# A change to a kernel

A Trainium2 kernel in raw Bass. Each change is traced through the code before it is run; then its result is given, and at the end why.

## The inputs

From the reference program:

~~~python
D_MODEL = 2048
BATCH = 1
SEQ = 256
DEPTH = 1
HG_HEADS = 8
HG_KDIM = 128
HG_VDIM = 128
HG_QF = HG_HEADS * HG_KDIM
HG_WIDTH = HG_HEADS * HG_VDIM
HG_CHUNK = 64
AT_HEADS = 16
AT_KV_HEADS = 2
AT_HEAD_DIM = 64
AT_GROUP = AT_HEADS // AT_KV_HEADS
AT_WIDTH = AT_HEADS * AT_HEAD_DIM
AT_KV_WIDTH = AT_KV_HEADS * AT_HEAD_DIM
WINDOW = 128
BLOCK = 128
D_FF = 4 * D_MODEL
EPS = 1e-6
SPLIT_SIZES = (HG_QF, HG_QF, HG_WIDTH, HG_WIDTH, AT_WIDTH, AT_KV_WIDTH, AT_KV_WIDTH, D_MODEL, D_MODEL)
D_IN = sum(SPLIT_SIZES)
N_DIFF_HEADS = 8
DIFF_QK_DIM = 64
DIFF_V_DIM = 2 * DIFF_QK_DIM
N_DSA_HEADS = 8
DSA_HEAD_DIM = 128
N_IDX_HEADS = 16
IDX_DIM = 64
INDEX_TOPK = 256
D_FF_2 = ((8 * D_MODEL // 3 + 255) // 256) * 256
ROPE_THETA = 500000.0
ROPE_FRACTION = 4
Q_BLOCK = 128
ADA_CHUNKS = 6
RMS_EPS = 1e-6
DIFF_Q = N_DIFF_HEADS * 2 * DIFF_QK_DIM
DIFF_K = N_DIFF_HEADS * 2 * DIFF_QK_DIM
DIFF_V = N_DIFF_HEADS * DIFF_V_DIM
DSA_Q = N_DSA_HEADS * DSA_HEAD_DIM
IDX_K = IDX_DIM
def setup_inputs(seed=0):
    out = dict(first_inputs(seed))
    for name, value in second_inputs(seed + 1).items():
        if name != "x":
            out[name + "_2"] = value
    return out
def setup_inputs(seed=0):
    import zlib
    import numpy as np
    out = dict(_drawn_inputs(seed))
    spreads = {}
    factors = {'q_norm': 3.48,
     'k_norm': 3.366,
     'sinks': 6.792,
     'g_attn_pre_2': 3.259,
     'g_attn_post_2': 4.676,
     'g_ffn_pre_2': 3.479,
     'g_ffn_post_2': 4.841,
     'lambda_q1_2': 64.0,
     'lambda_k1_2': 200.0,
     'lambda_q2_2': 4.103,
     'g_diff_sub_2': 5.543}
    for name, (base, spread) in spreads.items():
        noise = np.random.default_rng([zlib.crc32(name.encode()), seed]).standard_normal(out[name].shape)
        drawn = base * np.exp(spread * noise) if base else spread * noise
        out[name] = __import__('jax').numpy.asarray(drawn.astype(out[name].dtype))
    for name, factor in factors.items():
        out[name] = (out[name] * factor).astype(out[name].dtype)
    return out
~~~

## The kernel

This version passes the check below. Parts that the changes do not touch are left out, as marked.

~~~python
from contextlib import ExitStack
import numpy as np
import concourse.bass as bass
from concourse import mybir
F32 = mybir.dt.float32
F32R = mybir.dt.float32r
I32 = mybir.dt.int32
ACT = mybir.ActivationFunctionType
ALU = mybir.AluOpType
AX = mybir.AxisListType
P = 128
T = 256
D = 2048
ND = D // P
EPS = 1e-6
NEG = -1e30
TAKEN = -3e38
TOPK = 64
SC = 3 * P
QT = (slice(0, P), slice(P, SC))
# ... lines 21 to 30 left out
        self.panel = before.panel + sum(before.steps) if before else 0
        self.step = before.step + len(before.steps) if before else 0
        self.steps = steps
L1 = Layer(None, [4] * 11)
LGY = Layer(L1, [4, 2] * 8)
L4 = Layer(LGY, [4] * 4)
LF1 = Layer(L4, [4] * 32)
L7 = Layer(LF1, [4] * 11)
L8 = Layer(L7, [4] * 4)
LF2 = Layer(L8, ([4] * 12) * 2 + [4] * 6 + [3] * 4)
# ... lines 41 to 47 stand in the diff
N_SMALL = 10
def build(nc, x, norm_mix, w_in, lb_logits, hg_norm, q_norm, k_norm, sinks, w_hg_out, w_at_out,
          w_out, norm_ffn, w_up, w_down, c_2, positions_2, w_ada_2, b_ada_2, g_attn_pre_2,
# ... lines 51 to 55 left out
    with ctx:
        base = 16512
        def at(name, shape, dt, kb):
            return nc.alloc_sbuf_tensor_at(name, shape, dt, offset=base + int(kb * 1024))
# ... lines 60 to 64 left out
        ada_w = at("ada_w", [P, 2, 1024], F32, 112)
        ada_acc = at("ada_acc", [P, 1024], F32, 120)
# ... lines 67 to 72 left out
        oat = at("oat", [P, 8, 2 * T], F32R, 140)
# ... lines 74 to 82 stand in the diff
        ident = at("ident", [P, P], F32, 199)
# ... lines 84 to 86 left out
        ones = at("ones", [P, P], F32, 200)
# ... lines 88 to 91 left out
        cols = at("cols", [P, NCOL + 96], F32, 203.5)
# ... lines 93 to 100 stand in the diff
        eps = sm_cols[:, 32:33]
# ... lines 102 to 146 left out
        ps = ctx.enter_context(nc.psum_tensor("ps", [P, 8, 512], F32))
        sems = {}
        def sem(name):
            if name not in sems:
                sems[name] = ctx.enter_context(nc.semaphore(name))
            return sems[name]
# ... lines 153 to 155 left out
        ada_loaded = [sem(f"ada_loaded{i}") for i in range(4)]
        ada_used, ada_summed, ada_read = sem("ada_used"), sem("ada_summed"), sem("ada_read")
# ... lines 158 to 165 left out
        def _(sp):
            slots = raw[:].rearrange("p s (k n) -> p s k n", k=KT_PANEL)
            def load(p, slot, parts):
                sp.wait_ge(wl_ready, 2 * p + 2)
# ... lines 170 to 185 stand in the diff
            for k in range(4):
                load(40 + k, k, [(0, 256, ks(win, k)[:, :, 5120:5376])])
            whg, wat = (kview(w).rearrange("p k (c n) -> p k c n", n=256) for w in (w_hg_out, w_at_out))
            for i in range(2):
                for s in range(4):
                    n0 = 1024 * i + 256 * s
                    for k in range(4):
                        load(LGY.panel + 24 * i + 6 * s + k, (6 * s + k) % 4,
                             [(0, 256, ks(win, k)[:, :, bass.ds(n0 + G_HG, 256)]),
                              (256, 256, ks(win, k)[:, :, bass.ds(n0 + G_AT, 256)])])
                    for k in range(2):
# ... lines 197 to 258 stand in the diff
                    load(tail + 4 * s + k, k, [(0, 256, ks(wg, k)[:, :, 4096 + 256 * s:4352 + 256 * s]),
# ... lines 260 to 265 left out
            for q in range(4):
                sp.wait_ge(sem("out_rows"), 2 * q + 2)
                sp.dma_start(out_v[:, :, 512 * q:512 * q + 512], xout[:, :, 512 * q:512 * q + 512]
                             ).then_inc(sem("out_stored"), 16)
            sp.wait_ge(sem("out_stored"), 64)
        def feat(i):
            return cols[:, i:i + 1]
        norms = [
            (xt, 0, cols[:, C_NFFN:C_NFFN + ND], None),
            (xt, 0, a1, mod[:, 0:ND]),
            (z, 0, ga, None),
            (xt, 0, a2, mod[:, 48:48 + ND]),
# ... lines 278 to 283 stand in the diff
        MIXED_EARLY = (range(0, 4), range(4, 8), range(8, 11), range(11, 14))
        FILL_MIX, FILL_MIXED, FILL_FFN, FILL_A, FILL_ATT, FILL_F = range(6)
# ... lines 286 to 301 left out
        SWA = dict(groups=4, sm=smw1, pt=pt1, outs=4, tiles=2, free="out_lo", steps=9, s=vsems("swa"),
# ... lines 303 to 305 left out
                   src=lambda o: o,
                   out=lambda g, o: ps[half(o), 4 + o // 2, 0:T])
        DIFF = dict(groups=4, sm=smw2, pt=pt2, outs=2, tiles=2, free="out_hi", steps=8, s=vsems("diff"),
# ... lines 309 to 311 left out
                    src=lambda o: 2 * o,
                    out=lambda g, o: ps[:, 4 + o, 0:T])
        DSA = dict(groups=2, sm=smw2, pt=pt2, outs=4, tiles=4, free="out_hi", steps=8, s=vsems("dsa"),
# ... lines 315 to 317 left out
                   src=lambda o: o,
                   out=lambda g, o: ps[:, 4 + o, 0:T])
        def bank(t, n):
# ... lines 321 to 330 stand in the diff
                    if split is not None:
                        pe.wait_ge(split[0], split[1] + 2 * h + 2)
                    pe.wait_ge(wl_ready, 2 * (p + dp) + h + 9)
                    for n, (c0, m) in enumerate(tiles):
                        b = bank(t, n)
                        for kk in range(2):
                            k = 2 * h + kk
                            end = k == 4 * panels - 1
                            x2 = rhs(n, k)
                            w0 = 512 * kk + c0
                            nc.tensor.matmul(ps[0:m, b, :], wh[:, slot, w0:w0 + m], x2, start=k == 0, stop=False)
                            mm = nc.tensor.matmul(ps[0:m, b, 0:T], wl[:, slot, w0:w0 + m], x2[:, 0:T],
                                                  start=False, stop=end)
# ... lines 344 to 351 stand in the diff
                pe.wait_ge(tile_summed, 4 * (t + dt) + 4)
                pe.wait_ge(ada_used, 16 * chunk + 20)
                for j in range(8):
                    mm = nc.tensor.matmul(ps[:, bank(t, 0), j:j + 1], ada_acc[:, j * P:(j + 1) * P], ones[:, 0:1],
                                          start=True, stop=True)
                mm.then_inc(ada_summed, 1)
            FULL = [(0, P), (P, P), (2 * P, P), (3 * P, P)]
            def from_hs(n, k):
# ... lines 360 to 362 left out
            def norm_sums(k, t):
                if k in AT_ONCE:
# ... lines 365 to 371 stand in the diff
                    pe.wait_ge(tile_summed, 4 * t + 4)
                    pe.wait_ge(sem("squares_folded"), 2 * AHEAD.index(k) + 2)
                    for j in range(2):
# ... lines 375 to 381 stand in the diff
                for n in ns:
# ... lines 383 to 399 left out
            def attention(v, first=None):
# ... lines 401 to 409 left out
                def turn(g):
# ... lines 411 to 413 left out
                    for o in range(outs):
                        src = sm[:, g % 2, v["src"](o), :]
# ... lines 416 to 466 left out
            pe.wait_ge(sem("hs_lo"), 8)
            for s in range(2):
# ... lines 469 to 475 stand in the diff
                step(4 * s, 0, s, 0, FULL, from_hs)
# ... lines 477 to 547 left out
            attention(SWA)
# ... lines 549 to 564 stand in the diff
            def ffn_chunk(c, first=False):
                for s in range(4):
# ... lines 567 to 587 stand in the diff
                                 start=True, stop=True).then_inc(sem("rope_turned"), 1)
            def rope_turns(s):
                pe.wait_ge(tile_summed, 4 * (L7.step + s + 1) + 4)
                for j, r in enumerate(ropes_of(s)):
                    rope_turn(r, bank(L7.step + s + 1, 1 + j))
            for s in ROPE_STEPS:
# ... lines 594 to 600 stand in the diff
# ... lines 601 to 631 left out
            def diff_norms():
                pe.wait_ge(DIFF["s"]["out_hi"], 8)
                pair_sums(PN_DIFF, 4)
# ... lines 635 to 641 stand in the diff
            norm_sums(NORM_MIXED, LF2.step)
# ... lines 643 to 656 stand in the diff
                step(LF2.panel + 120 + 3 * s, 0, LF2.step + 30 + s, 0, FULL, from_ff, panels=3,
                     split=(ff2_lo, 32) if s == 0 else None)
            norm_sums(NORM_FF, LF2.step + 34)
# ... lines 660 to 667 left out
        def _(act):
            def feed(h, dp):
# ... lines 670 to 672 left out
                if q == 0:
                    act.wait_ge(raw_loaded[slot], PANEL_INC * (h // 8 + 1) + PANEL_INC // 4 * dp)
# ... lines 675 to 677 left out
            def copy_halves(t, dt, p_end, dp, widths=(P, P, P, P)):
                last = len(widths) - 1
                for n, m in enumerate(widths):
                    if n < last:
                        act.wait_ge(tile_done, 3 * (t + dt) + n + 1)
                    else:
                        act.wait_ge(half_used, 2 * (p_end + dp) + 4)
# ... lines 685 to 687 left out
            def square(k, j, ready, n):
                src, first, _, _ = norms[k]
                act.wait_ge(ready, n)
                if j >= 2:
                    if k in AT_ONCE:
                        act.wait_ge(sem("squares_read"), 4 * AT_ONCE.index(k) + j - 1)
# ... lines 694 to 700 stand in the diff
                    act.wait_ge(sem("squares_read"), 4 * AT_ONCE.index(k) + 4)
                else:
                    act.wait_ge(sem("norm_summed"), AHEAD.index(k) + 1)
                nc.scalar.activation(rstd[:, 0, :], ps[:, bank(t, 0), 0:T], ACT.Sqrt, bias=eps, scale=1.0 / D
                                     ).then_inc(sem("rooted"), 1)
            def gain(k, j):
                if k not in RESIDUAL:
                    return
                src, first, col, _ = norms[k]
# ... lines 710 to 774 left out
                    for t in range(v["tiles"]):
# ... lines 776 to 847 left out
            def two_steps(lay, i):
                for s in range(2):
                    p, t = lay.panel + 4 * s, lay.step + s
# ... lines 851 to 857 stand in the diff
# ... lines 858 to 862 left out
            def func(t0, fn, steps):
                act.wait_ge(tile_summed, 4 * steps + 8)
# ... lines 865 to 914 left out
            def gates_and_outputs(s, i):
                p, t = LGY.panel + 6 * s, LGY.step + 2 * s
                for h in range(8):
                    feed(2 * p + h + 4, 12 * i)
                copy_halves(t, 4 * i, p + 4, 12 * i)
                for n in range(4):
                    act.wait_ge(tile_summed, 4 * (t + 4 * i) + n + 9)
                    nc.scalar.activation(gt[:, n, :], ts[:, n, :], ACT.Sigmoid).then_inc(sem("gate_ready"), 1)
                for h in range(4):
                    feed(2 * p + 12 + h, 12 * i)
                    if s == 7:
                        mixed_high(MIXED_EARLY[h])
                copy_halves(t + 1, 4 * i, p + 6, 12 * i)
            def mixed_high(tiles):
# ... lines 929 to 935 stand in the diff
                gates_and_outputs(s, 0)
            mixed_high(range(14, ND))
            last_steps(L4.panel, L4.step, NORM_FFN, sem("xt_updated"), 0)
# ... lines 939 to 950 left out
            def down(c):
                for s in range(4, 8):
                    p, t = LF1.panel + 4 * s, LF1.step + s
                    for h in range(8):
                        feed(2 * p + h + 4, 32 * c)
# ... lines 956 to 969 stand in the diff
                    feed(2 * (L7.panel + 4 * s) + h + 4, 0)
                copy_halves(L7.step + s, 0, L7.panel + 4 * s + 4, 0, widths=(P,) * 4 if s < 10 else (P, P, 80))
            keys_out(Z_IK, 1, 2)
            act.dma_start(mask[:], k_causal).then_inc(sem("causal_loaded"), 16)
            act.wait_ge(ada_read, 10)
# ... lines 975 to 1006 left out
            def gated(p, dp, t, dt, u):
                for h in range(8):
                    feed(2 * p + h + 4, dp)
                copy_halves(t, dt, p + 4, dp)
                for n in range(2):
                    act.wait_ge(tile_summed, 4 * (t + dt) + n + 9)
                    nc.scalar.activation(gt[:, n, :], ts[:, n, :], ACT.Silu).then_inc(sem("silu_ready"), 1)
# ... lines 1014 to 1020 stand in the diff
                        gated(p, 48 * c, t, 12 * c, (16 * c, 2 * s, 2 * s))
# ... lines 1022 to 1027 left out
            last_steps(LF2.panel + 120, LF2.step + 30, NORM_FF, sem("ff_added"), 32, halves=6)
# ... lines 1029 to 1034 left out
        def _(dve):
            chain = [0]
            def link(ins):
                chain[0] += 1
                ins.then_inc(sem("dve_chain"), 1)
                dve.wait_ge(sem("dve_chain"), chain[0])
                return ins
            def feed(h, dp):
                if h >= N_HALVES:
                    return
                slot, q = (h // 2) % RAW_SLOTS, h % 2
# ... lines 1046 to 1051 stand in the diff
                                        ).then_inc(tile_summed, inc)
            def summed(t, dt, n):
                dve.wait_ge(tile_summed, 4 * (t + dt) + n + 9)
            def fold(k, j):
# ... lines 1056 to 1061 stand in the diff
                for j in tiles:
                    dve.wait_ge(sem("hs_hi"), ND * FILL_FFN + j + 1)
                    nc.vector.scalar_tensor_tensor(out=hs[:, j, T:2 * T], in0=xt[:, j, :],
                                                   scalar=cols[:, C_NFFN + j:C_NFFN + j + 1], in1=hs[:, j, 0:T],
                                                   op0=ALU.mult, op1=ALU.subtract).then_inc(sem("hs_lo"), 1)
# ... lines 1067 to 1078 left out
                dve.wait_ge(sem("rooted"), k + 1)
# ... lines 1080 to 1083 left out
                                        ).then_inc(sem("hs_lo"), 1)
            def norm_fill(k, fill):
                src, first, gain, _ = norms[k]
# ... lines 1087 to 1090 left out
                            dve.wait_ge(sem("hs_lo"), ND * fill + j - 3)
# ... lines 1092 to 1096 left out
            def norm_residual(k):
                src, first, _, _ = norms[k]
# ... lines 1099 to 1122 left out
            def attention(v, low=None, between=None, first=None):
                s, sm, outs = v["s"], v["sm"], v["outs"]
                def mask_and_max(g):
# ... lines 1126 to 1128 left out
                    for m in range(4):
                        dve.wait_ge(s["scored"], 4 * g + m + 1)
                        dst = sm[:, b, m, :]
                        if v is SWA:
                            slope = float(np.float32(2.0) ** np.float32(-8.0 * (4 * g + m + 1) / 16))
                            ins = nc.vector.scalar_tensor_tensor(out=dst, in0=mask[:], scalar=-slope, in1=ps[:, m, 0:SC],
# ... lines 1135 to 1183 left out
                    for t in range(v["tiles"]):
                        i = v["tiles"] * g + t
# ... lines 1186 to 1224 left out
                                               op0=ALU.mult, op1=ALU.subtract).then_inc(sem("hs_lo"), 1)
# ... lines 1226 to 1277 left out
            def two_steps(lay, i, finish):
                for s in range(2):
                    p, t = lay.panel + 4 * s, lay.step + s
# ... lines 1281 to 1287 stand in the diff
            def hg_shift(lo, n):
# ... lines 1289 to 1339 left out
            for i in range(10):
# ... lines 1341 to 1350 left out
                if 1 <= i <= 8:
                    h = i - 1
                    dve.wait_ge(sem("hg_kv"), 2 * h + 2)
                    for c in range(3):
                        kv = ps[:, 4 + h % 2, c * P:(c + 1) * P]
                        if c == 0:
                            ins = nc.vector.tensor_copy(st[:, h % 2, 0, :], kv)
                        else:
                            dve.wait_ge(sem("hg_state"), 3 * h + c)
                            ins = nc.vector.scalar_tensor_tensor(
                                out=st[:, h % 2, c, :], in0=st[:, h % 2, c - 1, :],
                                scalar=dl[:, h % 4, c:c + 1], in1=kv, op0=ALU.mult, op1=ALU.add)
                        ins.then_inc(sem("hg_state"), 1)
# ... lines 1364 to 1376 left out
            for h in range(8):
                dve.wait_ge(sem("ohg_hi"), h + 1)
# ... lines 1379 to 1406 stand in the diff
                    if s == 7 and h >= 8:
                        mixed_low(MIXED_EARLY[h - 8])
                dve.wait_ge(sem("gate_ready"), 8 * i + 4 * s + 4)
                for n in range(4):
                    total(t + 1, 4 * i, n, ts[:, n, :])
                for n in range(4):
                    summed(t + 1, 4 * i, n)
                    nc.vector.tensor_tensor(ts[:, n, :], ts[:, n, :], gt[:, n, :], ALU.mult
                                            ).then_inc(sem("gated"), 1)
                for n in range(2):
                    dve.wait_ge(sem("gated"), 8 * i + 4 * s + n + 3)
                    nc.vector.tensor_tensor(z[:, 4 * i + 2 * s + n + Z_MIX, :], ts[:, n, :], ts[:, 2 + n, :],
                                            ALU.add).then_inc(sem("mixture"), 1)
            def mixed_low(tiles):
                for j in tiles:
# ... lines 1422 to 1428 stand in the diff
                gates_and_outputs(s, 0)
            mixed_low(range(14, ND))
            dve.wait_ge(sem("xt_reloaded"), 16)
            def to_x(i, s, t):
                for n in range(4):
                    total(t, 2 * i, n, ts[:, n, :])
                for n in range(4):
                    summed(t, 2 * i, n)
                    x1 = xt[:, 8 * i + 4 * s + n, :]
                    nc.vector.tensor_tensor(x1, x1, ts[:, n, :], ALU.add).then_inc(sem("xt_updated"), 1)
            last_steps(L4.panel, NORM_FFN, lambda s: to_x(0, s, L4.step + s))
            def ffn_steps(c, steps, first=False):
                for s in steps:
# ... lines 1442 to 1454 stand in the diff
                    if s < 4:
# ... lines 1456 to 1465 left out
                        for n in range(4):
                            dve.wait_ge(sem("ff_hi"), 16 * c + u + n + 1)
                            nc.vector.tensor_tensor(ff[:, u + n, T:2 * T], ts[:, n, :], ff[:, u + n, 0:T],
                                                    ALU.subtract).then_inc(sem("ff_lo"), 1)
                    else:
                        for n in range(4):
                            summed(t, 8 * c, n)
# ... lines 1473 to 1479 stand in the diff
                link(nc.vector.scalar_tensor_tensor(out=dst, in0=mod[:, m0:m0 + ND], scalar=one,
                                                    in1=cols[:, c0:c0 + ND], op0=ALU.add, op1=ALU.mult))
            dve.wait_ge(ada_read, 4)
            modulate(a1, 16, C_GAPRE, 1.0)
            norm_fill(NORM_A, FILL_A)
# ... lines 1485 to 1494 stand in the diff
                dve.wait_ge(sem("rope_turned"), r + 1)
# ... lines 1496 to 1504 left out
            def rope_add(r):
                t0, n, _ = ropes[r]
                dve.wait_ge(sem("rope_cos"), r + 1)
                nc.vector.tensor_tensor(z[:, t0:t0 + n, :], z[:, t0:t0 + n, :], ts[:, 2 * (r % 2):2 * (r % 2) + n, :],
                                        ALU.add).then_inc(sem("rope_done"), 1)
# ... lines 1510 to 1540 left out
            def pick(g):
                n = 8 * g
                for _ in range(TOPK // 8 // 4):
                    for find in (True, False):
                        for qt in range(2):
                            if n >= 2:
                                dve.wait_ge(picked, n - 1)
                            if find:
                                ins = nc.vector.max(m8[:, qt, :], sc[:, QT[qt]])
                            else:
                                ins = nc.vector.match_replace(sc[:, QT[qt]], m8[:, qt, :], sc[:, QT[qt]], TAKEN)
# ... lines 1552 to 1564 left out
            for j in range(ND):
                dve.wait_ge(sem("hs_hi"), ND * FILL_ATT + j + 1)
                nc.vector.tensor_tensor(hs[:, j, T:2 * T], z[:, Z_DV + j, :], hs[:, j, 0:T], ALU.subtract
                                        ).then_inc(sem("hs_lo"), 1)
            last_steps(L8.panel, NORM_MIXED, lambda s: to_z(0, s, L8.step + s))
# ... lines 1570 to 1580 stand in the diff
                    dve.wait_ge(sem("silu_ready"), u[0] + u[1] + n + 1)
                    summed(t, dt, 2 + n)
                    nc.vector.tensor_tensor(ts[:, 2 + n, :], ts[:, 2 + n, :], gt[:, n, :], ALU.mult
                                            ).then_inc(sem("ff2_value"), 1)
                for n in range(2):
                    dve.wait_ge(sem("ff2_hi"), u[0] + u[1] + n + 1)
                    nc.vector.tensor_tensor(ff[:, u[2] + n, T:2 * T], ts[:, 2 + n, :], ff[:, u[2] + n, 0:T],
                                            ALU.subtract).then_inc(sem("ff2_lo"), 1)
            def accumulate(t, dt, s):
                for n in range(4):
                    total(t, dt, n, ts[:, n, :])
                for n in range(4):
# ... lines 1593 to 1610 stand in the diff
            for s in range(6):
                gated(LF2.panel + 96 + 4 * s, 0, LF2.step + 24 + s, 0, (32, 2 * s, 2 * s))
            last_steps(LF2.panel + 120, NORM_FF, lambda s: accumulate(LF2.step + 30 + s, 0, s), halves=6)
# ... lines 1614 to 1664 left out
~~~

## The check

Each version is built for the chip and then run in the instruction-level simulator with its race detector on. The run must end, and the outputs must be finite and agree with the reference within bounds. A version can fail by a data race, a semaphore race, a deadlock, NaN or inf, wrong values, a read of memory that it has not written, or a refusal by the build. The simulator fills memory that was never written with NaN and refuses most reads of bytes that still belong to an earlier tile.

## Change 1, to the kernel above

~~~diff
--- before.py
+++ after.py
@@ -41,7 +41,26 @@
 N_PANELS = LF2.panel + sum(LF2.steps)
 N_HALVES = 2 * N_PANELS
 WH_SLOTS = 4
-ADA_HALVES = [{0: 0, 2: 1, 5: 2, 7: 3}, {0: 4, 2: 5, 5: 6, 7: 7}, {0: 8, 2: 9, 5: 10, 7: 11}, {0: 12, 1: 13, 2: 14, 3: 15}]
+ADA_STEPS = ([LGY.panel + 6 * s for s in range(4, 8)] + [L4.panel + 4 * s for s in range(4)]
+             + [LF1.panel + 4 * s for s in range(32)] + [LF2.panel + 4 * s for s in range(1, 9)])
+ADA_PLACES = [(-1, 6)] + [(s, h) for s in range(3) for h in (0, 2, 4, 6)] + [(2, 7), (3, 0), (3, 1)]
+ADA_SUMS, ADA_CLOSES = 3, 5
+def ada_half(chunk, step, h):
+    first = ADA_STEPS[4 * chunk] if step < 0 else ADA_STEPS[4 * chunk + step]
+    if step < 0:
+        first -= 6 if chunk == 0 else 4
+    return 2 * first + h
+ADA_ADDED = {ada_half(m, *ADA_PLACES[k]): 16 * m + k for m in range(12) for k in range(16)}
+ADA_LAST = LF2.panel + 5
+ADA_LOADED = {ADA_LAST: [160, 161, 162, 163]}
+for at_half, n in ADA_ADDED.items():
+    if n + 4 < 160 or 164 <= n + 4 < 192:
+        ADA_LOADED.setdefault((at_half + 4) // 2, []).append(n + 4)
+ADA_SUMMED = {ada_half(m, 3, ADA_SUMS): m for m in range(12)}
+ADA_CLOSED = {ada_half(m, 3, ADA_CLOSES): m for m in range(12)}
+ADA_BEFORE = {ADA_STEPS[4 * m + 3] + 4: m for m in range(12)}
+ADA_BANKS = ([LGY.step + 15, L4.step + 4] + [LF1.step + 4 * m + 4 for m in range(8)]
+             + [LF2.step + 5, LF2.step + 9])
 RAW_SLOTS = 4
 PANEL_INC = 64
 N_VECTORS = 15
@@ -74,9 +93,9 @@
         te = at("te", [P, 4, T], F32, 172)
         ts = at("ts", [P, 4, T], F32, 176)
         gt = at("gt", [P, 4, T], F32, 180)
-        sq = at("sq", [P, 2, 4, T], F32, 184)
-        ada_more1 = at("ada_more1", [P, 2, 1024], F32, 184)
-        ada_more2 = at("ada_more2", [P, 2, 1024], F32, 156)
+        sq_first = at("sq_first", [P, 2, 4, T], F32, 156)
+        sq_last = at("sq_last", [P, 2, 4, T], F32, 184)
+        ada_more = at("ada_more", [P, 2, 1024], F32, 184)
         mask = at("mask", [P, SC], F32, 192)
         trig = at("trig", [P, 2, 2, T], F32, 194)
         rot = at("rot", [P, 2, P], F32, 198)
@@ -93,8 +112,7 @@
         mod = at("mod", [P, 96], F32, 204.5)
         sm_cols = at("sm_cols", [P, 256], F32, 205)
         lam_in = at("lam_in", [P, 4, 64], F32, 206)
-        ada_ring1 = [ada_w[:, 0, :], ada_w[:, 1, :], ada_more1[:, 0, :], ada_more1[:, 1, :]]
-        ada_ring2 = [ada_w[:, 0, :], ada_w[:, 1, :], ada_more2[:, 0, :], ada_more2[:, 1, :]]
+        ada_ring = [ada_w[:, 0, :], ada_w[:, 1, :], ada_more[:, 0, :], ada_more[:, 1, :]]
         bada = cols[:, NCOL:NCOL + 96]
         csil = sm_cols[:, 0:16]
         lbc, omlb = sm_cols[:, 16:24], sm_cols[:, 24:32]
@@ -170,16 +188,21 @@
                 for n, (c0, width, src) in enumerate(parts):
                     inc = 16 if n < len(parts) - 1 else PANEL_INC - 16 * n
                     sp.dma_start(slots[:, slot, :, c0:c0 + width], src).then_inc(raw_loaded[slot], inc)
+                if p == ADA_LAST:
+                    sp.wait_ge(sem("squares_read"), 4)
+                for n in ADA_LOADED.get(p, []):
+                    ada_load(n)
             def ks(v, k):
                 return v[:, KT_PANEL * k:KT_PANEL * (k + 1)]
-            def ada_load(chunk, k, ring):
-                sp.wait_ge(ada_used, 16 * chunk + k + 1)
-                sp.dma_start(ring[k % 4], w_ada_2[0, k * P:(k + 1) * P, bass.ds(1024 * chunk, 1024)]
+            def ada_load(n):
+                chunk, k = n // 16, n % 16
+                sp.wait_ge(ada_used, n + 1)
+                sp.dma_start(ada_ring[k % 4], w_ada_2[0, k * P:(k + 1) * P, 1024 * chunk:1024 * chunk + 1024]
                              ).then_inc(ada_loaded[k % 4], 16)
             for t in range(2):
                 sp.dma_start(xin[:, t, :], x[0, t * P:(t + 1) * P, :]).then_inc(x_loaded[t], 16)
             sp.wait_ge(vectors_loaded, 16 * N_VECTORS)
-            with sp.Fori(0, 5) as i:
+            for i in range(0, 5):
                 for s in range(2):
                     for k in range(4):
                         load(8 * i + 4 * s + k, k, [(0, 512, win[:, 4 * k:4 * k + 4, bass.ds(1024 * i + 512 * s, 512)])])
@@ -197,62 +220,48 @@
                         load(LGY.panel + 24 * i + 6 * s + 4 + k, (6 * s + 4 + k) % 4,
                              [(0, 256, ks(whg, k)[:, :, bass.ds(4 * i + s, 1), :].rearrange("p k c n -> p k (c n)")),
                               (256, 256, ks(wat, k)[:, :, bass.ds(4 * i + s, 1), :].rearrange("p k c n -> p k (c n)"))])
-                    if (i, s) == (0, 3):
+                    if (i, s) == (0, 1):
                         sp.wait_ge(sem("swa_out_lo"), 8)
-                    if 3 <= 4 * i + s < 7:
-                        for k in range(4):
-                            ada_load(0, 4 * (4 * i + s - 3) + k, ada_ring1)
+                        for n in range(4):
+                            ada_load(n)
             sp.wait_ge(sem("swa_out_lo"), 8)
             sp.dma_start(xt[:].rearrange("p j t -> p (j t)"), xt_spill).then_inc(sem("xt_reloaded"), 16)
             def plain(lay, w, steps):
-                with sp.Fori(0, steps // 2) as i:
+                for i in range(0, steps // 2):
                     for s in range(2):
                         for k in range(4):
                             load(lay + 8 * i + 4 * s + k, k,
                                  [(0, 512, w[:, 4 * k:4 * k + 4, bass.ds(1024 * i + 512 * s, 512)])])
             plain(L4.panel, kview(w_out), 4)
-            sp.wait_ge(sem("hs_lo"), 2 * ND)
             wup = kview(w_up)
             wdn = w_down[0].rearrange("(k p) n -> p k n", p=P)
-            with sp.Fori(0, 4) as c:
+            for c in range(0, 4):
                 for s in range(4):
                     for k in range(4):
                         load(LF1.panel + 32 * c + 4 * s + k, k,
                              [(0, 512, ks(wup, k)[:, :, bass.ds(2048 * c + 512 * s, 512)])])
-                        ada_load(2 * c + 1, 4 * s + k, ada_ring2)
                 for s in range(4):
                     for k in range(4):
                         load(LF1.panel + 32 * c + 16 + 4 * s + k, k,
                              [(0, 512, wdn[:, bass.ds(16 * c + 4 * k, 4), 512 * s:512 * s + 512])])
-                        ada_load(2 * c + 2, 4 * s + k, ada_ring2)
             for s in range(10):
                 for k in range(4):
                     load(L7.panel + 4 * s + k, k, [(0, 512, ks(win2, k)[:, :, 512 * s:512 * s + 512])])
-                    if (s, k) == (2, 0):
-                        sp.wait_ge(sem("rooted"), 2)
-                    if 2 <= s <= 5:
-                        ada_load(9, 4 * (s - 2) + k, ada_ring1)
             for k in range(4):
                 load(L7.panel + 40 + k, k, [(0, 336, ks(win2, k)[:, :, 5120:5456])])
             plain(L8.panel, kview(w_o_2), 4)
             wg, wu = kview(w_gate_2), kview(w_up_2)
             wd2 = w_down_2[0].rearrange("(k p) n -> p k n", p=P)
-            with sp.Fori(0, 2) as c:
+            for c in range(0, 2):
                 for s in range(8):
                     for k in range(4):
                         load(LF2.panel + 48 * c + 4 * s + k, k,
                              [(0, 256, ks(wg, k)[:, :, bass.ds(2048 * c + 256 * s, 256)]),
                               (256, 256, ks(wu, k)[:, :, bass.ds(2048 * c + 256 * s, 256)])])
-                        if s and k < 2:
-                            if (s, k) == (1, 0):
-                                sp.wait_ge(sem("squares_read"), 4)
-                            ada_load(c + 10, 2 * s - 2 + k, ada_ring1)
                 for s in range(4):
                     for k in range(4):
                         load(LF2.panel + 48 * c + 32 + 4 * s + k, k,
                              [(0, 512, wd2[:, bass.ds(16 * c + 4 * k, 4), 512 * s:512 * s + 512])])
-                        if s == 0 and k < 2:
-                            ada_load(c + 10, 14 + k, ada_ring1)
             tail = LF2.panel + 96
             for s in range(6):
                 for k in range(4):
@@ -278,6 +287,8 @@
             (z, Z_FF2, gf, None),
         ]
         NORM_FFN, NORM_A, NORM_MIXED, NORM_F, NORM_FF = range(5)
+        def squares_of(k):
+            return sq_first if k in (NORM_FFN, NORM_A) else sq_last
         AT_ONCE = [NORM_F]
         RESIDUAL = [NORM_MIXED, NORM_FF]
         AHEAD = [NORM_FFN, NORM_A, NORM_MIXED, NORM_FF]
@@ -321,10 +332,10 @@
             return 4 * (t % 2) + n
         @block.tensor
         def _(pe):
-            def step(p, dp, t, dt, tiles, rhs, panels=4, split=None, ada=None, ada_at=5, ada_before=None, between=None):
-                if ada_before is not None:
-                    pe.wait_ge(ada_read, ada_before)
+            def step(p, dp, t, dt, tiles, rhs, panels=4, split=None, between=None):
                 pe.wait_ge(tile_summed, 4 * (t + dt) + 4)
+                if p + dp in ADA_BEFORE:
+                    pe.wait_ge(ada_read, ADA_BEFORE[p + dp] + 1)
                 last = len(tiles) - 1
                 for h in range(2 * panels):
                     slot = (2 * p + h) % WH_SLOTS
@@ -344,8 +355,8 @@
                         if h == 2 * panels - 1 and n < last:
                             mm.then_inc(tile_done, 1 if n < last - 1 else 4 - last)
                     mm.then_inc(half_used, 1)
-                    if ada is not None and h == ada_at:
-                        ada_sums(ada, t + 1, dt)
+                    if 2 * (p + dp) + h in ADA_SUMMED:
+                        ada_sums(ADA_SUMMED[2 * (p + dp) + h], t + 1, dt)
                     if between is not None and h == panels - 1:
                         between()
             def ada_sums(chunk, t, dt):
@@ -365,7 +376,7 @@
                     for j in range(4):
                         pe.wait_ge(sem("squared"), 4 * k + j + 1)
                         for i in range(4):
-                            mm = nc.tensor.matmul(ps[:, bank(t, 0), 0:T], ones[:], sq[:, j % 2, i, :],
+                            mm = nc.tensor.matmul(ps[:, bank(t, 0), 0:T], ones[:], sq_last[:, j % 2, i, :],
                                                   start=(j == 0 and i == 0), stop=(j == 3 and i == 3))
                         mm.then_inc(sem("squares_read"), 1)
                 else:
@@ -375,7 +386,7 @@
                         if j:
                             pe.wait_ge(sem("squared"), 4 * k + 4)
                         for i in range(4):
-                            mm = nc.tensor.matmul(ps[:, bank(t, 0), 0:T], ones[:], sq[:, j, i, :],
+                            mm = nc.tensor.matmul(ps[:, bank(t, 0), 0:T], ones[:], squares_of(k)[:, j, i, :],
                                                   start=(j == 0 and i == 0), stop=(j == 1 and i == 3))
                     mm.then_inc(sem("norm_summed"), 1)
             def pair_sums(ns, b):
@@ -469,7 +480,7 @@
                 if s:
                     pe.wait_ge(sem("hs_lo"), ND)
                 step(4 * s, 0, s, 0, FULL, from_hs, split=(sem("hs_lo"), 0) if s == 0 else None)
-            with pe.Fori(1, 3) as i:
+            for i in range(1, 3):
                 for s in range(2):
                     step(4 * s, 8 * i, s, 2 * i, FULL, from_hs)
             for s in range(6, 10):
@@ -549,16 +560,15 @@
             pe.wait_ge(SWA["s"]["out_lo"], 8)
             def from_heads(n, k):
                 return (ohg if n < 2 else oat)[:, k, :]
-            def gates_and_outputs(s, i, ada=None, ada_before=None):
+            def gates_and_outputs(s, i):
                 p, t = LGY.panel + 6 * s, LGY.step + 2 * s
-                step(p, 12 * i, t, 4 * i, FULL, from_hs, ada_before=ada_before)
-                step(p + 4, 12 * i, t + 1, 4 * i, FULL, from_heads, panels=2, ada=ada, ada_at=1)
-            with pe.Fori(0, 2) as i:
+                step(p, 12 * i, t, 4 * i, FULL, from_hs)
+                step(p + 4, 12 * i, t + 1, 4 * i, FULL, from_heads, panels=2)
+            for i in range(0, 2):
                 for s in range(2):
                     gates_and_outputs(s, i)
             for s in range(4, 8):
-                gates_and_outputs(s, 0, ada=0 if s == 7 else None)
-            pe.wait_ge(ada_read, 1)
+                gates_and_outputs(s, 0)
             for s in range(4):
                 step(L4.panel + 4 * s, 0, L4.step + s, 0, FULL, from_hs,
                      split=(sem("hs_lo"), ND * FILL_MIXED) if s == 0 else None)
@@ -567,21 +577,19 @@
                     if first and s == 1:
                         pe.wait_ge(sem("rooted"), NORM_FFN + 1)
                     step(LF1.panel + 4 * s, 32 * c, LF1.step + s, 8 * c, FULL, from_hs,
-                         ada=2 * c + 1 if s == 3 else None,
                          split=(sem("hs_lo"), ND * FILL_FFN) if first and s == 0 else None,
                          between=(lambda: norm_sums(NORM_FFN, LF1.step + 1)) if first and s == 0 else None)
                 for s in range(4):
                     step(LF1.panel + 16 + 4 * s, 32 * c, LF1.step + 4 + s, 8 * c, FULL, from_ff,
-                         split=(sem("ff_lo"), 16 * c) if s == 0 else None,
-                         ada=2 * c + 2 if s == 3 else None, ada_before=2 * c + 2 if s == 0 else None)
-                pe.wait_ge(ada_read, 2 * c + 3)
+                         split=(sem("ff_lo"), 16 * c) if s == 0 else None)
             ffn_chunk(0, first=True)
-            with pe.Fori(1, 4) as c:
+            for c in range(1, 4):
                 ffn_chunk(c)
+            pe.wait_ge(ada_read, 10)
             norm_sums(NORM_A, L7.step)
             for s in range(6):
                 step(L7.panel + 4 * s, 0, L7.step + s, 0, FULL, from_hs,
-                     split=(sem("hs_lo"), ND * FILL_A) if s == 0 else None, ada=9 if s == 5 else None)
+                     split=(sem("hs_lo"), ND * FILL_A) if s == 0 else None)
             def rope_turn(r, b):
                 t0, n, w = ropes[r]
                 nc.tensor.matmul(ps[:, b, 0:n * T], rot[:, w, :], z[:, t0:t0 + n, :].rearrange("p a t -> p (a t)"),
@@ -594,7 +602,6 @@
                 if s > 6:
                     pe.wait_ge(sem("rope_sin"), 3 * (s - 6))
                 step(L7.panel + 4 * s, 0, L7.step + s, 0, FULL if s < 10 else FULL[:2] + [(2 * P, 80)], from_hs,
-                     ada_before=10 if s == 6 else None,
                      between=lambda s=s: rope_turns(s))
             pe.wait_ge(tile_summed, 4 * L8.step + 8)
             nc.tensor.matmul(ps[:, 7, 0:T], dup[0:64, 0, :], z[0:64, Z_IKW, :], start=True, stop=True
@@ -635,7 +642,7 @@
                 pe.wait_ge(sem("spread_loaded"), 32)
                 pair_spreads(PN_DIFF, (4, 5, 6, 7))
             attention(DSA, first=diff_norms)
-            with pe.Fori(0, 2) as i:
+            for i in range(0, 2):
                 for s in range(2):
                     step(L8.panel + 4 * s, 8 * i, L8.step + s, 2 * i, FULL, from_hs,
                          split=(sem("hs_lo"), ND * FILL_ATT) if s == 0 else None)
@@ -643,14 +650,13 @@
             pe.wait_ge(sem("rooted"), NORM_MIXED + 1)
             norm_sums(NORM_F, LF2.step)
             ff2_lo = sem("ff2_lo")
-            with pe.Fori(0, 2) as c:
+            for c in range(0, 2):
                 for s in range(8):
                     step(LF2.panel + 4 * s, 48 * c, LF2.step + s, 12 * c, FULL, from_hs,
                          split=(sem("hs_lo"), ND * FILL_F) if s == 0 else None)
                 for s in range(4):
                     step(LF2.panel + 32 + 4 * s, 48 * c, LF2.step + 8 + s, 12 * c, FULL, from_ff,
-                         split=(ff2_lo, 16 * c) if s == 0 else None, ada=c + 10 if s == 1 else None,
-                         ada_before=c + 11 if s == 2 else None)
+                         split=(ff2_lo, 16 * c) if s == 0 else None)
             for s in range(6):
                 step(LF2.panel + 96 + 4 * s, 0, LF2.step + 24 + s, 0, FULL, from_hs)
             for s in range(4):
@@ -694,7 +700,7 @@
                     else:
                         act.wait_ge(sem("squares_folded"), 2 * AHEAD.index(k) + j - 1)
                 buf = j % 2 if k in AT_ONCE else min(j, 1)
-                nc.scalar.activation(sq[:, buf, :, :], src[:, first + 4 * j:first + 4 * j + 4, :], ACT.Square
+                nc.scalar.activation(squares_of(k)[:, buf, :, :], src[:, first + 4 * j:first + 4 * j + 4, :], ACT.Square
                                      ).then_inc(sem("squared"), 1)
             def norm_root(k, t):
                 if k in AT_ONCE:
@@ -851,7 +857,7 @@
                     for h in range(8):
                         feed(2 * p + h + 4, 8 * i)
                     copy_halves(t, 2 * i, p + 4, 8 * i)
-            with act.Fori(1, 3) as i:
+            for i in range(1, 3):
                 two_steps(L1, i)
             def hg_exps(lo, n, shifted):
                 b = slice(lo % 4, lo % 4 + n)
@@ -929,7 +935,7 @@
                 for j in tiles:
                     act.wait_ge(sem("mixture"), j + 1)
                     nc.scalar.activation(hs[:, j, 0:T], z[:, Z_MIX + j, :], ACT.Copy).then_inc(sem("hs_hi"), 1)
-            with act.Fori(0, 2) as i:
+            for i in range(0, 2):
                 for s in range(2):
                     gates_and_outputs(s, i)
             for s in range(4, 8):
@@ -956,14 +962,14 @@
                     copy_halves(t, 8 * c, p + 4, 32 * c)
             hidden(0, first=True)
             down(0)
-            with act.Fori(1, 3) as c:
+            for c in range(1, 3):
                 hidden(c)
                 down(c)
             hidden(3)
             last_steps(LF1.panel + 96 + 16, LF1.step + 28, NORM_A, sem("xt_updated"), 64)
             norm_root(NORM_A, L7.step)
             hs_high(FILL_A, shift=norms[NORM_A][3])
-            with act.Fori(0, 3) as i:
+            for i in range(0, 3):
                 two_steps(L7, i)
             for s in ROPE_STEPS:
                 for h in range(8):
@@ -1014,7 +1020,7 @@
                 for n in range(2):
                     act.wait_ge(sem("ff2_value"), u[0] + u[1] + n + 1)
                     nc.scalar.activation(ff[:, u[2] + n, 0:T], ts[:, 2 + n, :], ACT.Copy).then_inc(sem("ff2_hi"), 1)
-            with act.Fori(0, 2) as c:
+            for c in range(0, 2):
                 for s in range(12):
                     p, t = LF2.panel + 4 * s, LF2.step + s
                     if s < 8:
@@ -1046,6 +1052,25 @@
                 dve.wait_ge(wh_ready, h + 2 * dp + 1)
                 nc.vector.tensor_tensor(wl[:, h % WH_SLOTS, :], raw[:, slot, HALF * q:HALF * (q + 1)],
                                         wh[:, h % WH_SLOTS, :], ALU.subtract).then_inc(wl_ready, 1)
+                at_half = h + 2 * dp - 4
+                if at_half in ADA_ADDED:
+                    ada_add(ADA_ADDED[at_half] // 16, ADA_ADDED[at_half] % 16)
+                if at_half in ADA_CLOSED:
+                    ada_close(ADA_CLOSED[at_half])
+            def ada_add(chunk, k):
+                dve.wait_ge(ada_loaded[k % 4], 64 * chunk + 16 * (k // 4 + 1))
+                if k == 0:
+                    dve.wait_ge(ada_summed, chunk + 1)
+                    ins = nc.vector.tensor_scalar(ada_acc[:], ada_ring[0], csil[:, 0:1], None, ALU.mult)
+                else:
+                    dve.wait_ge(ada_used, 16 * chunk + k + 4)
+                    ins = nc.vector.scalar_tensor_tensor(out=ada_acc[:], in0=ada_ring[k % 4], scalar=csil[:, k:k + 1],
+                                                         in1=ada_acc[:], op0=ALU.mult, op1=ALU.add)
+                ins.then_inc(ada_used, 1)
+            def ada_close(chunk):
+                dve.wait_ge(ada_summed, chunk + 2)
+                nc.vector.tensor_tensor(mod[:, 8 * chunk:8 * chunk + 8], ps[:, bank(ADA_BANKS[chunk], 0), 0:8],
+                                        bada[:, 8 * chunk:8 * chunk + 8], ALU.add).then_inc(ada_read, 1)
             def total(t, dt, n, dst, m=P, inc=1):
                 dve.wait_ge(half_copied, 4 * (t + dt) + n + 1)
                 nc.vector.tensor_tensor(dst, ps[0:m, bank(t, n), 0:T], te[0:m, n, :], ALU.add
@@ -1056,6 +1081,7 @@
                 dve.wait_ge(sem("squared"), 4 * k + j + 1)
                 if j == 2:
                     dve.wait_ge(sem("squares_folded"), 2 * AHEAD.index(k) + 1)
+                sq = squares_of(k)
                 nc.vector.tensor_tensor(sq[:, 0, :, :], sq[:, 0, :, :], sq[:, 1, :, :], ALU.add
                                         ).then_inc(sem("squares_folded"), 1)
             def ffn_low(tiles):
@@ -1281,7 +1307,7 @@
                     for h in range(8):
                         feed(2 * p + h + 4, 8 * i)
                     finish(i, s, t)
-            with dve.Fori(1, 3) as i:
+            for i in range(1, 3):
                 two_steps(L1, i, to_z)
             def chunked(a):
                 return a.rearrange("p h (c t) -> p (h c) t", t=64)
@@ -1379,28 +1405,10 @@
                 nc.vector.tensor_tensor(ohg[:, h, T:2 * T], z[:, Z_HI + h, :], ohg[:, h, 0:T], ALU.subtract
                                         ).then_inc(sem("ohg_lo"), 1)
             attention(SWA, oat)
-            def ada_add(chunk, k, ring):
-                dve.wait_ge(ada_loaded[k % 4], 64 * chunk + 16 * (k // 4 + 1))
-                if k == 0:
-                    dve.wait_ge(ada_summed, chunk + 1)
-                    ins = nc.vector.tensor_scalar(ada_acc[:], ring[0], csil[:, 0:1], None, ALU.mult)
-                else:
-                    dve.wait_ge(ada_used, 16 * chunk + k + 4)
-                    ins = nc.vector.scalar_tensor_tensor(out=ada_acc[:], in0=ring[k % 4], scalar=csil[:, k:k + 1],
-                                                         in1=ada_acc[:], op0=ALU.mult, op1=ALU.add)
-                ins.then_inc(ada_used, 1)
-            def ada_close(chunk, t):
-                dve.wait_ge(ada_summed, chunk + 2)
-                nc.vector.tensor_tensor(mod[:, bass.ds(8 * chunk, 8)], ps[:, bank(t, 0), 0:8],
-                                        bada[:, bass.ds(8 * chunk, 8)], ALU.add).then_inc(ada_read, 1)
             def gates_and_outputs(s, i):
                 p, t = LGY.panel + 6 * s, LGY.step + 2 * s
                 for h in range(12):
                     feed(2 * p + h + 4, 12 * i)
-                    if s >= 4 and h in (1, 3, 5, 7):
-                        ada_add(0, 4 * (s - 4) + h // 2, ada_ring1)
-                    if (s, h) == (7, 10):
-                        ada_close(0, t + 2)
                     if h == 7:
                         for n in range(4):
                             total(t, 4 * i, n, ts[:, n, :])
@@ -1422,7 +1430,7 @@
                     dve.wait_ge(sem("hs_hi"), ND * FILL_MIXED + j + 1)
                     nc.vector.tensor_tensor(hs[:, j, T:2 * T], z[:, Z_MIX + j, :], hs[:, j, 0:T], ALU.subtract
                                             ).then_inc(sem("hs_lo"), 1)
-            with dve.Fori(0, 2) as i:
+            for i in range(0, 2):
                 for s in range(2):
                     gates_and_outputs(s, i)
             for s in range(4, 8):
@@ -1442,13 +1450,9 @@
                     p, t = LF1.panel + 4 * s, LF1.step + s
                     for h in range(8):
                         feed(2 * p + h + 4, 32 * c)
-                        if h in ADA_HALVES[s % 4]:
-                            ada_add(2 * c + 1 + s // 4, ADA_HALVES[s % 4][h], ada_ring2)
-                        if s % 4 == 3 and h == 7:
-                            ada_close(2 * c + 1 + s // 4, t + 1)
                         if first and (s, h) == (0, 6):
                             rstd_of(NORM_FFN)
-                        if isinstance(c, int) and c == 3 and s >= 6 and h == 4:
+                        if c == 3 and s >= 6 and h == 4:
                             fold(NORM_A, s - 5)
                     for n in range(4):
                         total(t, 8 * c, n, ts[:, n, :])
@@ -1473,7 +1477,7 @@
                             x1 = xt[:, 4 * (s - 4) + n, :]
                             nc.vector.tensor_tensor(x1, x1, ts[:, n, :], ALU.add).then_inc(sem("xt_updated"), 1)
             ffn_steps(0, range(8), first=True)
-            with dve.Fori(1, 3) as c:
+            for c in range(1, 3):
                 ffn_steps(c, range(8))
             ffn_steps(3, range(8))
             def modulate(dst, m0, c0, one):
@@ -1485,10 +1489,6 @@
             for s in range(6):
                 for h in range(8):
                     feed(2 * (L7.panel + 4 * s) + h + 4, 0)
-                    if s >= 2 and h in ADA_HALVES[s - 2]:
-                        ada_add(9, ADA_HALVES[s - 2][h], ada_ring1)
-                    if (s, h) == (5, 7):
-                        ada_close(9, L7.step + s + 1)
                 to_z(0, s, L7.step + s)
             def rope_parts(r, b):
                 t0, n, w = ropes[r]
@@ -1570,11 +1570,9 @@
             link(nc.vector.memset(z[:, Z_FF2:Z_FF2 + ND, :], 0.0))
             norm_residual(NORM_MIXED)
             norm_fill(NORM_F, FILL_F)
-            def gated(p, dp, t, dt, u, ada=None):
+            def gated(p, dp, t, dt, u):
                 for h in range(8):
                     feed(2 * p + h + 4, dp)
-                    if ada is not None and h in (2, 5):
-                        ada_add(ada[0], ada[1] + h // 5, ada_ring1)
                 for n in range(4):
                     total(t, dt, n, ts[:, n, :])
                 for n in range(2):
@@ -1593,18 +1591,14 @@
                     summed(t, dt, n)
                     y = z[:, Z_FF2 + 4 * s + n, :]
                     nc.vector.tensor_tensor(y, y, ts[:, n, :], ALU.add).then_inc(sem("ff_added"), 1)
-            with dve.Fori(0, 2) as c:
+            for c in range(0, 2):
                 for s in range(12):
                     p, t = LF2.panel + 4 * s, LF2.step + s
                     if s < 8:
-                        gated(p, 48 * c, t, 12 * c, (16 * c, 2 * s, 2 * s), ada=(c + 10, 2 * s - 2) if s else None)
+                        gated(p, 48 * c, t, 12 * c, (16 * c, 2 * s, 2 * s))
                     else:
                         for h in range(8):
                             feed(2 * p + h + 4, 48 * c)
-                            if s == 8 and h in (2, 5):
-                                ada_add(c + 10, 14 + h // 5, ada_ring1)
-                            if (s, h) == (9, 7):
-                                ada_close(c + 10, t + 1)
                         accumulate(t, 12 * c, s - 8)
             dve.wait_ge(ada_read, 12)
             modulate(gf, 80, C_GFPOST, 0.0)
~~~

### Trace

1. Hunks in order.
- Constants: `ADA_HALVES` goes. `ADA_STEPS`, `ADA_PLACES`, `ADA_ADDED`, `ADA_LOADED`, `ADA_SUMMED`, `ADA_CLOSED`, `ADA_BEFORE` and `ADA_BANKS` come.
- SBUF: `sq` (184) splits into `sq_first` (156) and `sq_last` (184). `ada_more` sits at 184, and one `ada_ring` replaces two.
- SP: `load` issues the `ada_load(n)` of its panel. Loads 0 to 3 move to (0, 1). The waits on `hs_lo` 2*ND and `rooted` 2 go. `Fori` loops become Python loops.
- `squares_of(k)` selects the squares buffer.
- PE: `step` looks up `ADA_BEFORE` and `ADA_SUMMED`; `ada_read` waits move.
- ACT: `square` writes `squares_of(k)`; loops unroll.
- DVE: `feed` calls `ada_add` and `ada_close`; `fold` uses `squares_of`; old call sites go.

2. Do the tables cover 12 chunks of 16? `ADA_STEPS` has 4+4+32+8 = 48 entries, and `ADA_PLACES` has 1+12+3 = 16. Chunk 0 uses the LGY steps 4 to 7, chunk 1 uses L4, chunks 2 to 9 use LF1, and chunks 10 and 11 use LF2 steps 1 to 8. Place (-1, 6) of chunk 0 is panel LGY+18, half 6. In chunk 1 it is 2*(LGY+44)+6 = 2*LGY+94, which is iteration s=7, h=10 of `gates_and_outputs`, after chunk 0's close at h=5. Elsewhere h=6 also follows the close at h=5. Keys are distinct.

3. Does DVE find the right keys? `feed(2*p + h + 4, dp)` gives `at_half = h + 2 * dp - 4`, which is 2*(p+dp)+h. For i=1, s=1 in LGY, p=LGY+6 and dp=12, so the base is 2*(LGY+18). With `for c in range(...)` every such value is an int, so dictionary tests work. In LF2 at c=1 the keys lie 96 halves later and match nothing.

4. `ada_used` counts. The PE wait `16 * chunk + 20` after 16 adds means a start of 4, and `ada_add` agrees with `16 * chunk + k + 4`. `ada_load(n)` waits n+1: loads 0 to 3 pass at once, and load 4 waits 5, the end of add 0. Load 164 waits 165, the end of add 160. The ring slot is therefore free, and two loads on one `ada_loaded` semaphore are never in flight together, as the Trainium skill's DMA page demands. DVE waits `64 * chunk + 16 * (k // 4 + 1)`; for n=160 that is 656, and slot 0 has had n=0,4,...,160, which is 41*16 = 656.

5. Are all loads issued, in order? The guard takes n+4<160 and 164..191; 160 to 163 are seeded at LF2+5 and 0 to 3 are explicit. n=160 has at_half 2*LF2+6, so load 164 appends to the seeded list of LF2+5 and follows 163. Near a chunk end, (2,6) and (2,7) share a panel, and so do (3,0) and (3,1); lists ascend. Load 20 falls on LGY+49 = L4+1, after load 19 on LGY+44. Every one is issued once.

6. Can SP block itself? Load n+4 sits after `load(p)` with p=(at_half+4)//2. Add n follows the feed of half at_half+4, which lies in panel p, already issued. That feed needs half at_half used by PE, also fed before. At LF2+5, `squares_read` 4 comes from `norm_sums(NORM_F, LF2.step)`, issued by PE before LF2 and needing no ada data of loads 160 and up. At (0, 1), `swa_out_lo` 8 is awaited after panel LGY+11, whose own wait 2p+2 means half 2*LGY+15 was fed; the printed `gates_and_outputs` feeds it after `attention(SWA, oat)`. No cycle.

7. PE sums and DVE close. In a chunk's last step t, after h=3, `ada_sums` waits `tile_summed` 4*(t+1)+4. Since `summed` uses offset 9, the start is 8, so this means the totals of step t-1. In printed DVE loops those precede iteration t. The last add is at h=1, and the halves PE needs to reach h=3 were fed in iteration t-1. `ada_close` at h=5 waits `chunk + 2`, needing only this. For chunk 0, t=LGY.step+14 and the awaited totals close the s=6 iteration. For chunk 11, PE enters step 8 after `ff2_lo`, which DVE raised earlier. For chunk 1 the feeds are in `last_steps`, whose DVE body is left out. Its printed callback `to_x` does the totals per step; the place of that call is unseen.

8. PSUM banks. t+1 is LGY.step+15, L4.step+4, LF1.step+4, ..., LF1.step+32, LF2.step+5 and LF2.step+9, equal to `ADA_BANKS`. The sums take bank 0 of the parity opposite to running step t, so DVE's close and PE's matmuls use different banks. ACT's copy of step t-1 from that bank precedes its total. Could the next step overwrite unread sums? `ADA_BEFORE` gives LGY+46, L4+16 = LF1.panel, ..., LF1+128 = L7.panel, LF2+20 and LF2+36, each an actual `p + dp`, waiting `ada_read` chunk+1. At L7 `norm_sums(NORM_A, L7.step)` uses the same bank before `step`; `pe.wait_ge(ada_read, 10)` stands ahead of it. `norm_sums(NORM_FFN, LF1.step + 1)` runs inside step 0, with no ada sums there.

9. `ada_acc` reuse. The k=0 add overwrites it after `ada_summed` chunk+1, raised by the previous chunk's last matmul; PE matmuls complete in program order, so all eight reads are finished. Later adds wait for the previous add's `ada_used`, which covers DVE's read after write.

10. Memory at 184..192. `ada_more` is 2*1024*4 = 8192 bytes, ending at mask's 192. It now stays live through L4 and LF1, where `sq` held NORM_FFN and NORM_A squares; both moved to `sq_first`. Chunk 9 ends in LF1. NORM_MIXED squares come at L8 and NORM_F after it, then loads 160 and up wait `squares_read` 4. NORM_FF's squares need `ff_added` past LF2 c=1, long after add 191. The removed `rooted` 2 wait guarded loads during L7 that no longer exist.

11. Memory at 156..164. `sq_first` is 8 KiB and ends below `te` at 172. The old code wrote these bytes by DMA only after `hs_lo` 2*ND and during LF1. Can ACT now square too early? NORM_FFN squares follow `xt_updated`, raised in `to_x` after L4 step 0. DVE reaches it after `mixed_low` for all 16 tiles, its MIXED `hs_lo` increments, and PE's step needed them all. So the old condition holds transitively. PE's reads of `ohg` and `oat` also precede L4. LF1 left 156 to the old ring, so `ff` is not there. NORM_A's squares are read by PE before L7's steps, and `to_z` writes follow those. Allocations at left-out lines remain unseen.

12. Ring at 112..124 and early loads 0 to 3: both old and new positions have the same named guard, `swa_out_lo` 8. The L4 phase is new for this ring; Z_MIX data already coexisted with it in LGY.

13. Readers of `mod`. `modulate(a1, 16, ...)` waits `ada_read` 4, four completed chunks, columns 0 to 31. ACT's NORM_A shift follows `norm_root`, which follows PE's norm sums after `ada_read` 10. `gf` waits 12. `fold` binds its local `sq`, and printed PE and ACT uses are renamed.

14. Weighing. No printed line yields a missing wait, wrong count or cycle. The riskiest access is ACT's write of `sq_first` at 156 without the old SP wait; `xt_updated`, issued by DVE after all of `mixed_low`, closes it. What stays open is the DVE body of `last_steps` and unseen neighbours of 112, 156 and 184. The forecast is a pass.

Verdict before the run: it passes the check (chance of passing: 84 in 100).

### Result

The version passed the check. It also gave the right result on a Trainium2 chip.

## Why change 1 passed

A near version failed with a data race:

~~~text
PsumBankConflict: PSUM bank conflict (core 0): PE WRITE(ps) and the earlier DVE READ(ps) both use PSUM bank 4, partitions 0-31, and nothing orders them: the earlier instruction is DVE instruction #1514 and engine PE is only synchronized with DVE instructions through #1512.
Prior Instruction I-24945 : DVE TensorTensor wait:S[ada_summed]>=11 out=[dt.float32@mod_82_set+72:[[96, 128], [1, 8]]] in=[dt.float32@ps_set+2048:[[4096, 128], [1, 8]], dt.float32@cols_81_set+196:[[220, 128], [1, 8]]] op=AluOpType.add  update:S[ada_read]++1
[cut]
~~~

From that version to this one:

~~~diff
--- before.py
+++ after.py
@@ -586,4 +586,5 @@
             for c in range(1, 4):
                 ffn_chunk(c)
+            pe.wait_ge(ada_read, 10)
             norm_sums(NORM_A, L7.step)
             for s in range(6):
@@ -1452,5 +1453,5 @@
                         if first and (s, h) == (0, 6):
                             rstd_of(NORM_FFN)
-                        if isinstance(c, int) and c == 3 and s >= 6 and h == 4:
+                        if c == 3 and s >= 6 and h == 4:
                             fold(NORM_A, s - 5)
                     for n in range(4):
~~~

The easiest place to break was PSUM bank 4 between the last `LF1` step and L7. `L7.step` is 63, so `norm_sums(NORM_A, L7.step)` writes `bank(63, 0)` = 4. Chunk 9's sums use `LF1.step + 32`, also 63, and `ada_close` reads them there.

`step` has its own `ADA_BEFORE` wait at L7's first panel, but `norm_sums` runs ahead of that step. Its `tile_summed` wait, 4*63+4 = 256, covers totals only through step 61. Its `squares_folded` wait of 4 reaches the fold at s = 7, h = 4. DVE then issues the h = 5 feed and the close. This fits the message: PE was synchronized through #1512 (likely that fold), while the close is #1514. The message names the pair: `ada_summed` >= 11 is chunk 9 + 2, and `mod` + 72 is 8*9.

`pe.wait_ge(ada_read, 10)` counts ten closes, so chunk 9's read has completed before PE writes. The deciding rule, that two engines' accesses to one bank and partition quadrant need an order, comes from the message. The Trainium skill's PSUM page agrees and calls the collision a hardware error.

The trace in hindsight. The forecast was right. Step 8 decided it: it placed chunk 9's sums at `LF1.step+32`, saw that `norm_sums(NORM_A, L7.step)` uses that bank before `step`, and named the wait. Steps 4, 5 and 7 recount correctly. Step 14 ranked `sq_first` as the riskiest access, while the near version broke on the bank of step 8. Step 7 left open the unseen DVE body of `last_steps`. Steps 10, 11 and 12 rested partly on left-out allocations and on where `z` and `ff` lie. The pass settles these doubts for the simulator, and the chip run gave the right result.

To carry over. When waits that protected a PSUM bank move into a shared step helper, look for matmuls issued outside that helper which write the same bank first. Compare each one's own waits with the last read of the bank on the other engine.
